# A change to a kernel

A Trainium2 kernel in Tile. Each change is traced through the code before it is run; then its result is given, and at the end why.

## The inputs

From the reference program:

~~~python
D_MODEL = 1024
BATCH = 1
SEQ = 1024
DEPTH = 1
DEC_BATCH = 8
DEC_SEQ = 4
PAST_LEN = 2048
PAGE_SIZE = 128
N_HEADS = 8
QK_NOPE = 64
QK_ROPE = 32
QK_HEAD = QK_NOPE + QK_ROPE
V_HEAD = 64
Q_LORA = 384
KV_LORA = 256
ROPE_THETA = 10000.0
Q_BLOCK = 128
D_CONV = D_MODEL // 2
CONV_WIDTH = 31
D_FF = -(-8 * D_MODEL // (3 * 256)) * 256
D_IN = 2 * D_CONV + Q_LORA + KV_LORA + QK_ROPE + 2 * D_MODEL
EPS = 1e-6
kernel_name = "conformer_conv_mla_gated_hybrid_step"
_drawn_inputs = setup_inputs
def setup_inputs(seed: int = 0) -> dict:
    key = jax.random.key(seed)
    ks = jax.random.split(key, 32)
    n_pages = PAST_LEN // PAGE_SIZE
    n_used = DEC_BATCH * n_pages
    n_phys = n_used + n_used // 4
    f32 = jnp.float32
    def w(k, shape, fan_in):
        return jax.random.normal(k, shape, f32) * (fan_in ** -0.5)
    def gain(k, shape):
        return 1.0 + 0.05 * jax.random.normal(k, shape, f32)
    page_table = jax.random.permutation(ks[5], n_phys)[:n_used].reshape(DEC_BATCH, n_pages).astype(jnp.int32)
    return {
        "x_prompt": jax.random.normal(ks[0], (BATCH, SEQ, D_MODEL), f32),
        "x_sample": jax.random.normal(ks[1], (DEC_BATCH, DEC_SEQ, D_MODEL), f32),
        "cache_kv_latent": jax.random.normal(ks[2], (DEPTH, n_phys, PAGE_SIZE, KV_LORA), f32),
        "cache_k_rope": jax.random.normal(ks[3], (DEPTH, n_phys, PAGE_SIZE, QK_ROPE), f32),
        "state_conv": 0.5 * jax.random.normal(ks[4], (DEPTH, DEC_BATCH, CONV_WIDTH - 1, D_CONV), f32),
        "page_table": page_table,
        "norm_mix_g": gain(ks[6], (DEPTH, D_MODEL)),
        "w_in": w(ks[7], (DEPTH, D_MODEL, D_IN), D_MODEL),
        "q_a_norm_g": gain(ks[8], (DEPTH, Q_LORA)),
        "w_uq": w(ks[9], (DEPTH, Q_LORA, N_HEADS * QK_HEAD), Q_LORA),
        "kv_a_norm_g": gain(ks[10], (DEPTH, KV_LORA)),
        "w_uk": w(ks[11], (DEPTH, KV_LORA, N_HEADS, QK_NOPE), KV_LORA),
        "w_uv": w(ks[12], (DEPTH, KV_LORA, N_HEADS, V_HEAD), KV_LORA),
        "q_norm_g": gain(ks[13], (DEPTH, QK_NOPE + QK_ROPE // 2)),
        "k_norm_g": gain(ks[14], (DEPTH, QK_NOPE + QK_ROPE // 2)),
        "w_o_mla": w(ks[15], (DEPTH, N_HEADS * V_HEAD, D_MODEL), N_HEADS * V_HEAD),
        "conv_w": w(ks[16], (DEPTH, CONV_WIDTH, D_CONV), CONV_WIDTH),
        "conv_b": 0.02 * jax.random.normal(ks[17], (DEPTH, D_CONV), f32),
        "conv_ln_g": gain(ks[18], (DEPTH, D_CONV)),
        "conv_ln_b": 0.02 * jax.random.normal(ks[19], (DEPTH, D_CONV), f32),
        "w_conv_out": w(ks[20], (DEPTH, D_CONV, D_MODEL), D_CONV),
        "w_out": w(ks[21], (DEPTH, D_MODEL, D_MODEL), D_MODEL),
        "norm_ffn_g": gain(ks[22], (DEPTH, D_MODEL)),
        "w_gate": w(ks[23], (DEPTH, D_MODEL, D_FF), D_MODEL),
        "w_up": w(ks[24], (DEPTH, D_MODEL, D_FF), D_MODEL),
        "w_down": w(ks[25], (DEPTH, D_FF, D_MODEL), D_FF),
    }
def setup_inputs(seed=0):
    import zlib
    import numpy as np
    out = dict(_drawn_inputs(seed))
    spreads = {}
    factors = {'cache_kv_latent': 2.683,
     'cache_k_rope': 5.086,
     'q_a_norm_g': 8.0,
     'q_norm_g': 8.0,
     'k_norm_g': 8.0,
     'conv_b': 4.168,
     'conv_ln_g': 2.938,
     'conv_ln_b': 8.0}
    for name, (base, spread) in spreads.items():
        noise = np.random.default_rng([zlib.crc32(name.encode()), seed]).standard_normal(out[name].shape)
        drawn = base * np.exp(spread * noise) if base else spread * noise
        out[name] = __import__('jax').numpy.asarray(drawn.astype(out[name].dtype))
    for name, factor in factors.items():
        out[name] = (out[name] * factor).astype(out[name].dtype)
    return out
~~~

## The kernel

This version passes the check below. Parts that the changes do not touch are left out, as marked.

~~~python
import math
from contextlib import ExitStack
import numpy as np
import concourse.bass as bass
import concourse.tile as tile
from concourse import bass_isa, mybir
from concourse.masks import make_identity
F32 = mybir.dt.float32
F32R = mybir.dt.float32r
I32 = mybir.dt.int32
AF = mybir.ActivationFunctionType
ALU = mybir.AluOpType
AX = mybir.AxisListType
PSUM = bass.MemoryType.PSUM
DRAM = bass.MemoryType.DRAM
P = 128
DM = 1024
NP_ = 1024
NS = 32
T = NP_ + NS
CH = 352
NCH = 3
NT = 9
H = 8
DN, DR, DH, DV = 64, 32, 96, 64
QL, KL = 384, 256
DC = 512
# ... lines 28 to 33 left out
NB, TN, NPG, PG = 8, 4, 16, 128
def f(ap):
    return ap.bitcast(F32)
def build(tc, a, o, upto="Z", dbg=None):
    nc = tc.nc
    live = []
    V, S, G, TE, SP = nc.vector, nc.scalar, nc.gpsimd, nc.tensor, nc.sync
    ctx = ExitStack()
    def pool(name, bufs=1, side="left", space=None):
# ... lines 43 to 51 left out
    def mm3(out, ks, lhs, rhs, first=True, last=True):
        n = 3 * len(ks)
        i = 0
        for k in ks:
            lh, ll = lhs(k)
            rh, rl = rhs(k)
            for l, r in ((lh, rh), (lh, rl), (ll, rh)):
                TE.matmul(out, l, r, start=first and i == 0, stop=last and i == n - 1)
                i += 1
    def split(hi, lo, src, eng=None):
        S.copy(hi, src)
        (eng or V).tensor_tensor(out=lo, in0=src, in1=f(hi), op=ALU.subtract)
# ... lines 64 to 66 left out
    ident = cp.tile([P, P], F32, name="ident")
    make_identity(nc, ident)
# ... lines 69 to 76 left out
    sg_d = dr.tile([16, P, T], F32, name="sg_d")
# ... lines 78 to 80 left out
    cc = ctp.tile([P, NT, DR], F32, name="cc")
    ss = ctp.tile([P, NT, DR], F32, name="ss")
    pe_all = ctp.tile([P, NT, DR], F32, name="pe_all")
    G.memset(pe_all, 0.0)
    wp = pool("wp")
    def wload(wpool, src, kb, n, eng=None, bufs=2, rbufs=2):
        wr = wpool.tile([P, DM], F32, tag="wr", name="wr", bufs=rbufs)
        SP.dma_start(wr[:, :kb * n].rearrange("p (k c) -> p k c", k=kb), src.rearrange("(k p) c -> p k c", p=P))
        wh = wpool.tile([P, DM], F32R, tag="wh", name="wh", bufs=bufs)
        wl = wpool.tile([P, DM], F32R, tag="wl", name="wl", bufs=bufs)
        split(wh[:, :kb * n], wl[:, :kb * n], wr[:, :kb * n], eng)
        return [w[:, :kb * n].rearrange("p (k c) -> p k c", k=kb) for w in (wh, wl)]
    def tmm1(ps, w, kb, c0, xh, xl, q, bufs=8):
        pt = ps.tile([P, 512], F32, tag="s", name="ps", bufs=bufs)
        mm3(pt[:, :CH], range(kb), lambda k: (w[0][:, k, c0:c0 + P], w[1][:, k, c0:c0 + P]),
            lambda k: (xh[:, k, q * CH:(q + 1) * CH], xl[:, k, q * CH:(q + 1) * CH]))
        return pt
    def tmm(ps, w, kb, c0, xh, xl):
        return [tmm1(ps, w, kb, c0, xh, xl, q) for q in range(NCH)]
    usp = pool("usp", side="right")
    us = usp.tile([P, 4, NB, 34], F32, name="us")
    cw = usp.tile([P, 4, CW], F32, name="cw")
    hp = pool("hp", side="right")
    hTh = hp.tile([P, 8, T], F32R, name="hTh")
    hTl = hp.tile([P, 8, T], F32R, name="hTl")
    pa = pool("pa", side="right")
    psa = pool("psa", space=PSUM)
    gbc = pa.tile([P, DM], F32, name="gbc")
    gqa = pa.tile([P, QL], F32, name="gqa")
    gkv = pa.tile([P, KL], F32, name="gkv")
    vec = pa.tile([20, P], F32, name="vec")
    w6h = pa.tile([P, 8, 672], F32R, name="w6h")
    w6l = pa.tile([P, 8, 672], F32R, name="w6l")
    xts = []
    def load_x(i):
        xt = pa.tile([P, DM], F32, tag="xt", name="xt", bufs=3)
        if i < 8:
            SP.dma_start(xt, a["x_prompt"][0, i * P:(i + 1) * P, :])
        else:
            SP.dma_start(xt[:NS], a["x_sample"].rearrange("b t d -> (b t) d"))
        xts.append(xt)
    def front(i):
        n, t0, xt = tok(i), i * P, xts[i]
        st = pa.tile([P, 4], F32, tag="st", name="st", bufs=3)
        xs = pa.tile([P, DM], F32, tag="xs", name="xs", bufs=2)
# ... lines 126 to 132 stand in the diff
                TE.transpose(pt[:, j, :n], xs[:n, (hf * 4 + j) * P:(hf * 4 + j + 1) * P], ident[:n, :n])
            split(hTh[:, hf * 4:hf * 4 + 4, t0:t0 + n], hTl[:, hf * 4:hf * 4 + 4, t0:t0 + n], pt[:, :, :n])
    cns = {}
    def mid(i):
        n, t0 = tok(i), i * P
        pd = psa.tile([P, 2, 512], F32, tag="d", name="pd", bufs=2)
        for bk, c0, w in ((0, 0, 384), (1, 384, 288)):
            mm3(pd[:n, bk, :w], range(8),
                lambda k: (hTh[:, k, t0:t0 + n], hTl[:, k, t0:t0 + n]),
                lambda k: (w6h[:, k, c0:c0 + w], w6l[:, k, c0:c0 + w]))
        st2 = pa.tile([P, 8], F32, tag="st2", name="st2", bufs=3)
        jk2 = pa.tile([P, QL], F32, tag="jk2", name="jk2", bufs=2)
        S.activation(jk2[:n], pd[:n, 0, :QL], AF.Square, accum_out=st2[:n, 0:1])
        S.activation(jk2[:n, :KL], pd[:n, 1, :KL], AF.Square, accum_out=st2[:n, 1:2])
        V.tensor_scalar(out=st2[:n, 2:3], in0=st2[:n, 0:1], scalar1=1.0 / QL, scalar2=EPS, op0=ALU.mult, op1=ALU.add)
        V.tensor_scalar(out=st2[:n, 3:4], in0=st2[:n, 1:2], scalar1=1.0 / KL, scalar2=EPS, op0=ALU.mult, op1=ALU.add)
        G.tensor_tensor(out=st2[:n, 4:6], in0=st2[:n, 2:4], in1=nhalf[:n, 0:2], op=ALU.pow)
        cn = pa.tile([P, 640], F32, tag="cn", name="cn", bufs=2)
        V.scalar_tensor_tensor(out=cn[:n, :QL], in0=pd[:n, 0, :QL], scalar=st2[:n, 4:5], in1=gqa[:n], op0=ALU.mult, op1=ALU.mult)
        V.scalar_tensor_tensor(out=cn[:n, QL:], in0=pd[:n, 1, :KL], scalar=st2[:n, 5:6], in1=gkv[:n], op0=ALU.mult, op1=ALU.mult)
        pr = pa.tile([P, 3, DR], F32, tag="pr", name="pr", bufs=2)
        S.copy(pr[:n, 0, :], pd[:n, 1, KL:KL + DR])
        G.tensor_tensor(out=pr[:n, 1, :], in0=pr[:n, 0, :], in1=cc[:n, i, :], op=ALU.mult)
        G.tensor_tensor(out=pr[:n, 2, 0:16], in0=pr[:n, 0, 16:32], in1=ss[:n, i, 0:16], op=ALU.mult)
        G.tensor_tensor(out=pr[:n, 2, 16:32], in0=pr[:n, 0, 0:16], in1=ss[:n, i, 16:32], op=ALU.mult)
        G.tensor_tensor(out=pe_all[:n, i, :], in0=pr[:n, 1, :], in1=pr[:n, 2, :], op=ALU.add)
        if i < 8:
            SP.dma_start(o["kvp"][0, 0, t0:t0 + n, :], cn[:n, QL:])
            SP.dma_start(o["krp"][0, 0, t0:t0 + n, :], pe_all[:n, i, :])
        else:
            SP.dma_start(o["kvs"].rearrange("l b t c -> (l b t) c"), cn[:n, QL:])
            SP.dma_start(o["krs"].rearrange("l b t c -> (l b t) c"), pe_all[:n, i, :])
            V.tensor_copy(csn, cn[:n, QL:])
        cns[i] = cn
    def back(i):
        n, t0, cn = tok(i), i * P, cns[i]
        p3 = psa.tile([P, 4, P], F32, tag="u", name="p3", bufs=2)
        p2 = psa.tile([P, 4, P], F32, tag="u", name="p2", bufs=2)
        for j in range(3):
            TE.transpose(p3[:, j, :n], cn[:n, j * P:(j + 1) * P], ident[:n, :n])
        for j in range(2):
            TE.transpose(p2[:, j, :n], cn[:n, (3 + j) * P:(4 + j) * P], ident[:n, :n])
        S.copy(cT[:, 0:3, t0:t0 + n], p3[:, 0:3, :n])
# ... lines 176 to 197 stand in the diff
    SP.dma_start(ss, a["ss"])
    SP.dma_start(vec[0:4], a["conv_b"][0].rearrange("(k p) -> k p", p=P))
    SP.dma_start(vec[4:8], a["conv_ln_g"][0].rearrange("(k p) -> k p", p=P))
    SP.dma_start(vec[8:12], a["conv_ln_b"][0].rearrange("(k p) -> k p", p=P))
    SP.dma_start(vec[12:20], a["norm_ffn_g"][0].rearrange("(k p) -> k p", p=P))
    cwn = wp.tile([P, DM], F32, tag="wr", name="cwn", bufs=2)[:CW, :DC]
    hist = wp.tile([P, DM], F32, tag="wr", name="hist", bufs=2)[:120].rearrange("p (g c) -> p g c", g=2)
# ... lines 205 to 211 stand in the diff
        if i + 2 < NT:
            front(i + 2)
        if i > 0:
            back(i - 1)
        if i == 4:
            pv = psa.tile([P, 512], F32, tag="u", name="pv", bufs=2)
            TE.transpose(pv[:, 0:20], vec, ident[:20, :20])
            S.copy(gsm, pv[:, 0:20])
            pw = psa.tile([P, 512], F32, tag="u", name="pw", bufs=2)
            for c in range(4):
                TE.transpose(pw[:, c * P:c * P + CW], cwn[:, c * P:(c + 1) * P], ident[:CW, :CW])
            S.copy(cw, pw.rearrange("p (c j) -> p c j", c=4)[:, :, :CW])
        if i == 5:
            for c in range(4):
                ph = psa.tile([P, 512], F32, tag="u", name="phi", bufs=2)
                for g in range(2):
# ... lines 228 to 234 stand in the diff
    def next_w():
        k = len(wq)
        if k < len(wcols):
# ... lines 238 to 244 stand in the diff
        return
    cvp = pool("cvp")
    cvh = cvp.tile([P, 4, T], F32R, name="cvh")
    cvl = cvp.tile([P, 4, T], F32R, name="cvl")
    pb = pool("pb", side="right")
    psb = pool("psb", space=PSUM)
    y = pb.tile([P, 4, T], F32, name="y")
    ups = {}
    def glu(c):
        pA = tmm(psb, next_w(), 8, 0, hTh, hTl)
        pG = tmm(psb, next_w(), 8, 0, hTh, hTl)
# ... lines 256 to 258 left out
        for q in range(NCH):
            sg = pb.tile([P, CH], F32, tag="sg", name="sg", bufs=2)
            S.activation(sg, pG[q][:, :CH], AF.Sigmoid)
            m = min(CH, NP_ - q * CH)
            V.tensor_tensor(up[:, 30 + q * CH:30 + q * CH + m], pA[q][:, :m], sg[:, :m], ALU.mult)
            if m < CH:
                V.tensor_tensor(us[:, c, :, 30:34], pA[q][:, m:CH].rearrange("p (b t) -> p b t", b=NB),
                                sg[:, m:CH].rearrange("p (b t) -> p b t", b=NB), ALU.mult)
    def gate(m):
        pg = tmm(psb, next_w(), 8, 0, hTh, hTl)
        sg = pb.tile([P, T], F32, tag="sgo", name="sgo", bufs=2)
        for q in range(NCH):
            S.activation(sg[:, q * CH:(q + 1) * CH], pg[q][:, :CH], AF.Sigmoid)
        SP.dma_start(sg_d[m], sg)
    def conv_steps():
        for c in range(4):
# ... lines 275 to 282 left out
            ysm = pb.tile([P, NB, TN], F32, tag="ysm", name="ysm", bufs=1)
            for t2 in range(2):
                prod = pb.tile([P, NB, 2, CW], F32, tag="prod", name="prod", bufs=1)
                for t in range(2):
                    G.tensor_tensor(out=prod[:, :, t, :], in0=us[:, c, :, 2 * t2 + t:2 * t2 + t + CW],
                                    in1=cw[:, c, :].unsqueeze(1).to_broadcast([P, NB, CW]), op=ALU.mult)
# ... lines 289 to 292 left out
            TE.transpose(pcs[:30, 0:P], up[:, NP_:NP_ + 30], ident)
            un = pb.tile([P, NS], F32, tag="un", name="un", bufs=1)
            G.tensor_copy(un.rearrange("p (b t) -> p b t", b=NB), us[:, c, :, 30:34])
            TE.transpose(pcs[:NS, P:2 * P], un, ident)
# ... lines 297 to 303 left out
    def adv(k):
        for _ in range(k):
            next(conv, None)
    ones = pb.tile([P, P], F32, name="ones")
    G.memset(ones, 1.0 / DC)
    lnp, lns = {}, {}
    def ln_add(q, x):
        s1 = pb.tile([P, CH], F32, tag="s1", name="s1", bufs=3)
        s2 = pb.tile([P, CH], F32, tag="s2", name="s2", bufs=1)
# ... lines 313 to 316 left out
    def ln_mm(q):
        lnp[q] = psb.tile([P, 512], F32, tag="s", name="ps", bufs=8)
        TE.matmul(lnp[q][:, :CH], ones, lns[q], start=True, stop=True)
    def ln_a(q):
        ln_add(q, [y[:, c, q * CH:(q + 1) * CH] for c in range(4)])
    def ln_b(q):
        cs = slice(q * CH, (q + 1) * CH)
        V.tensor_tensor(y[:, :, cs], y[:, :, cs], lnp[q][:, :CH].unsqueeze(1).to_broadcast([P, 4, CH]), ALU.subtract)
        sqa = pb.tile([P, 2, CH], F32, tag="sgo", name="sqa", bufs=2)
        sqb = pb.tile([P, 2, CH], F32, tag="sgo", name="sqb", bufs=2)
# ... lines 327 to 329 left out
    def ln_c(q):
        cs = slice(q * CH, (q + 1) * CH)
        v = pb.tile([P, CH], F32, tag="s2", name="s2", bufs=1)
        V.tensor_scalar(out=v, in0=lnp[q][:, :CH], scalar1=EPS, scalar2=None, op0=ALU.add)
        r = pb.tile([P, CH], F32, tag="rq_r", name="rq_r", bufs=1)
        t = pb.tile([P, CH], F32, tag="rq_t", name="rq_t", bufs=1)
        S.activation(t, v, AF.Sqrt)
        V.reciprocal(r, t)
        V.tensor_tensor(t, r, r, ALU.mult)
        V.tensor_tensor(t, t, v, ALU.mult)
        V.tensor_scalar(out=t, in0=t, scalar1=-0.5, scalar2=1.5, op0=ALU.mult, op1=ALU.add)
        V.tensor_tensor(r, r, t, ALU.mult)
        V.tensor_tensor(y[:, :, cs], y[:, :, cs], r.unsqueeze(1).to_broadcast([P, 4, CH]), ALU.mult)
# ... lines 343 to 356 stand in the diff
    g(9)
# ... lines 358 to 364 stand in the diff
        ln_a(q)
    g()
    for q in range(NCH):
        ln_mm(q)
    g()
    for q in range(NCH):
        ln_b(q)
    g()
    g()
    for q in range(NCH):
        ln_mm(q)
    g()
    for q in range(NCH):
        ln_c(q)
    g()
    w_c = [wload(wp, a["w_conv_out"][0, :, 0:2 * P], 4, 2 * P, G)]
    g()
    psb.release()
    pb.release()
    hp.release()
    usp.release()
# ... lines 386 to 390 left out
    sN = fpre.tile([P, 264], F32, tag="f2", name="sN")[:NS, 0:256].rearrange("p (b h t) -> p b h t", b=NB, h=H)
    idx = fpre.tile([P, NB], I32, name="idx")
    idx2 = fpre.tile([P, 2, NB], I32, name="idx2")
    qkv = pool("qkv", side="right")
    qn = qkv.tile([P, 8, H, DH], F32, name="qn")
    kn = qkv.tile([P, 8, H, DH], F32, name="kn")
    vhl = qkv.tile([P, 8, H, 2, DV], F32R, name="vhl")
    dq = pool("dq", side="right")
    def wnat(dp, src, kb, n, name):
        wh = dp.tile([P, kb, n], F32R, name=name + "h")
        wl = dp.tile([P, kb, n], F32R, name=name + "l")
        for k in range(kb):
            m = n if n <= 512 else n // 2
            for c0 in range(0, n, m):
                wr = dq.tile([P, 512], F32, tag="wnr", name="wnr", bufs=2)
                SP.dma_start(wr[:, :m], src[k * P:(k + 1) * P, c0:c0 + m])
                split(wh[:, k, c0:c0 + m], wl[:, k, c0:c0 + m], wr[:, :m], G)
        return wh, wl
    cqs = {}
    def d_splitq(i):
# ... lines 411 to 413 left out
        split(ch[:, :, :n], cl[:, :, :n], cT[:, 0:3, t0:t0 + n])
# ... lines 415 to 418 left out
    def c_in():
        m, q = divmod(len(sgs), NCH)
        sgs.append(pc.tile([P, CH], F32, tag="sgi", name="sgi", bufs=6))
        SP.dma_start(sgs[-1], sg_d[m, :, q * CH:(q + 1) * CH])
    for _ in range(4):
        c_in()
    for m2 in range(4):
        if m2 < 3:
            w_c.append(wload(wp, a["w_conv_out"][0, :, (m2 + 1) * 2 * P:(m2 + 2) * 2 * P], 4, 2 * P, G))
# ... lines 428 to 432 left out
        for e in range(2):
            m = 2 * m2 + e
            for q in range(NCH):
                pq = tmm1(psc, w_c[m2], 4, e * P, cvh, cvl, q)
                sg = sgs[NCH * m + q]
                V.tensor_tensor(sg, pq[:, :CH], sg, ALU.mult)
                if len(sgs) < 8 * NCH:
                    c_in()
                SP.dma_start(m1_d[m, :, q * CH:(q + 1) * CH], sg)
# ... lines 442 to 444 left out
    wp.release()
# ... lines 446 to 449 left out
    wuk = wnat(pd_, a["w_uk"][0].rearrange("c h d -> c (h d)"), 2, H * DN, "wuk")
# ... lines 451 to 456 left out
    V.scalar_tensor_tensor(out=gq, in0=gq, scalar=-SCALE, in1=gk, op0=ALU.mult, op1=ALU.mult)
    pe2 = pd_.tile([P, NT], F32, name="pe2")
    pes = pd_.tile([P, NT, DR], F32, name="pes")
    S.activation(pes, pe_all, AF.Square)
# ... lines 461 to 466 left out
    pts = pd_.tile([P, NB], I32, name="pts")
    for pg in range(NPG):
        SP.dma_start(pts[8 * pg:8 * pg + 8, :], a["page_table"][:, pg].partition_broadcast(8))
    sub = pd_.tile([P, NB], I32, name="sub")
    G.iota(sub, pattern=[[0, NB]], base=0, channel_multiplier=1)
    V.tensor_single_scalar(sub, sub, 7, op=ALU.bitwise_and)
    V.scalar_tensor_tensor(out=idx, in0=pts, scalar=8.0, in1=sub, op0=ALU.mult, op1=ALU.add)
    V.tensor_scalar(out=idx2[:, 0], in0=idx, scalar1=2.0, scalar2=None, op0=ALU.mult)
    V.tensor_scalar(out=idx2[:, 1], in0=idx, scalar1=2.0, scalar2=1.0, op0=ALU.mult, op1=ALU.add)
    def d_split(i):
# ... lines 477 to 479 left out
        if i < 8:
            split(ckh[:, :, t0:t0 + n], ckl[:, :, t0:t0 + n], cT[:, 3:5, t0:t0 + n])
    pks, sts = {}, {}
    def d_qk(i):
        n, t0 = tok(i), i * P
        ch, cl = cqs[i]
        st = sts[i] = pd_.tile([P, 3, 2, H], F32, tag="std", name="std", bufs=3)
        if i < 8:
            pk = pks[i] = psd.tile([P, 512], F32, tag="s", name="pk", bufs=4)
            mm3(pk[:n], range(2), lambda k: (ckh[:, k, t0:t0 + n], ckl[:, k, t0:t0 + n]),
                lambda k: (wuk[0][:, k, :], wuk[1][:, k, :]))
        pq = psd.tile([P, 2, 512], F32, tag="d", name="pq", bufs=2)
        for bk in range(2):
            mm3(pq[:n, bk, :384], range(3), lambda k: (ch[:, k, :n], cl[:, k, :n]),
                lambda k: (wuq[0][:, k, bk * 384:(bk + 1) * 384], wuq[1][:, k, bk * 384:(bk + 1) * 384]))
        if i < 8:
            sk = pd_.tile([P, H, DH], F32, tag="sqd", name="skd", bufs=2)
            S.activation(sk[:, :, 0:DN], pk.rearrange("p (h d) -> p h d", h=H), AF.Square)
            S.copy(kn[:, i, :, 0:DN], pk.rearrange("p (h d) -> p h d", h=H))
            V.tensor_reduce(st[:, 0, 1], sk[:, :, 0:DN], AX.X, ALU.add)
            V.tensor_scalar(out=st[:, 1, 1], in0=st[:, 0, 1], scalar1=pe2[:, i:i + 1], scalar2=1.0 / DH, op0=ALU.add, op1=ALU.mult)
            V.tensor_scalar(out=st[:, 1, 1], in0=st[:, 1, 1], scalar1=EPS, scalar2=None, op0=ALU.add)
# ... lines 502 to 505 left out
        V.tensor_reduce(st[:n, 0, 0], sq[:n], AX.X, ALU.add)
        r1 = pd_.tile([P, 2, H, DR], F32, tag="r1", name="r1", bufs=2)
        G.tensor_tensor(out=r1[:n, 0], in0=qt[:n, :, DN:], in1=cc[:n, i, :].unsqueeze(1).to_broadcast([n, H, DR]), op=ALU.mult)
        G.tensor_tensor(out=r1[:n, 1, :, 0:16], in0=qt[:n, :, DN + 16:], in1=ss[:n, i, 0:16].unsqueeze(1).to_broadcast([n, H, 16]), op=ALU.mult)
        G.tensor_tensor(out=r1[:n, 1, :, 16:32], in0=qt[:n, :, DN:DN + 16], in1=ss[:n, i, 16:32].unsqueeze(1).to_broadcast([n, H, 16]), op=ALU.mult)
        G.tensor_tensor(out=qt[:n, :, DN:], in0=r1[:n, 0], in1=r1[:n, 1], op=ALU.add)
    def d_sq(i):
        n = tok(i)
        st = sts[i]
        qt = qn[:, i] if i < 8 else qs
        V.tensor_scalar(out=st[:n, 1, 0], in0=st[:n, 0, 0], scalar1=1.0 / DH, scalar2=EPS, op0=ALU.mult, op1=ALU.add)
        nh = 2 if i < 8 else 1
        S.activation(st[:n, 0, 0:nh], st[:n, 1, 0:nh], AF.Sqrt)
    def d_post(i):
        n = tok(i)
        st = sts[i]
        qt = qn[:, i] if i < 8 else qs
        nh = 2 if i < 8 else 1
        v, t, r = (st[:n, z, 0:nh] for z in (1, 0, 2))
        V.reciprocal(r, t)
        V.scalar_tensor_tensor(out=t, in0=r, scalar=-0.5, in1=r, op0=ALU.mult, op1=ALU.mult)
        V.tensor_tensor(t, t, v, ALU.mult)
        V.scalar_tensor_tensor(out=r, in0=t, scalar=1.5, in1=r, op0=ALU.add, op1=ALU.mult)
        V.tensor_tensor(qt[:n], qt[:n], st[:n, 2, 0].unsqueeze(2).to_broadcast([n, H, DH]), ALU.mult)
        if i == 8:
            V.tensor_tensor(qs, qs, gq[:n].unsqueeze(1).to_broadcast([n, H, DH]), ALU.mult)
            return
        G.tensor_tensor(out=kn[:, i, :, 0:DN], in0=kn[:, i, :, 0:DN],
                        in1=st[:, 2, 1].unsqueeze(2).to_broadcast([P, H, DN]), op=ALU.mult)
        G.tensor_tensor(out=kn[:, i, :, DN:], in0=pe_all[:, i, :].unsqueeze(1).to_broadcast([P, H, DR]),
                        in1=st[:, 2, 1].unsqueeze(2).to_broadcast([P, H, DR]), op=ALU.mult)
    def d_v(i):
        t0 = i * P
        pvv = psd.tile([P, 512], F32, tag="s", name="pvv", bufs=4)
        mm3(pvv, range(2), lambda k: (ckh[:, k, t0:t0 + P], ckl[:, k, t0:t0 + P]), lambda k: (wuv[0][:, k, :], wuv[1][:, k, :]))
        split(vhl[:, i, :, 0, :], vhl[:, i, :, 1, :], pvv.rearrange("p (h d) -> p h d", h=H))
    def s_prep():
        qsn = pd_.tile([NS, H, DN], F32, name="qsn")
        G.tensor_copy(qsn, qs[:, :, 0:DN])
        qrp = pd_.tile([NS, H, 4, DR], F32, name="qrp")
        V.tensor_copy(qrp, qs[:, :, DN:].unsqueeze(2).to_broadcast([NS, H, 4, DR]))
        wukT = pd_.tile([P, 4, KL], F32, name="wukT")
        for p in range(4):
            pt = psd.tile([P, 512], F32, tag="s", name="ptw", bufs=4)
            for k in range(2):
                TE.transpose(pt[:, k * P:(k + 1) * P], wukr[:, k, p * P:(p + 1) * P], ident)
# ... lines 552 to 554 left out
        pt = psd.tile([P, 512], F32, tag="s", name="ptq", bufs=4)
        for p in range(4):
            TE.transpose(pt[:, p * NS:(p + 1) * NS], qsn[:, 2 * p:2 * p + 2, :].rearrange("p h d -> p (h d)"), ident[:NS, :NS])
        for e in range(2):
            ps4 = pt[e * DN:(e + 1) * DN, 0:P].rearrange("p (c q) -> p c q", c=4)
            S.copy(qsT[e * DN:(e + 1) * DN, :, e, :], ps4)
        pq = psd.tile([P, 512], F32, tag="s", name="pqp", bufs=4)
        for h in range(H):
            TE.transpose(pq[:, h * NS:(h + 1) * NS], qrp[:, h].rearrange("p j r -> p (j r)"), ident[:NS, :NS])
        V.tensor_copy(qpe, pq[:, 0:256].rearrange("p (h q) -> p h q", h=H))
        pq = psd.tile([P, 512], F32, tag="s", name="pqa", bufs=4)
        for k in range(2):
            for p in range(4):
                TE.matmul(pq[:, k * 256 + p * 64:k * 256 + (p + 1) * 64], wukT[:, p, k * P:(k + 1) * P],
                          qsT[:, p].rearrange("p e q -> p (e q)"), start=True, stop=True)
        V.tensor_copy(qab.rearrange("p k h q -> p (k h q)"), pq)
    def s_new():
        peTn = pd_.tile([DR, NS], F32, name="peTn")
        pt = psd.tile([P, 512], F32, tag="s", name="ptn", bufs=4)
        TE.transpose(pt[:DR, :NS], pe_all[:NS, 8, :], ident[:NS, :NS])
        S.copy(peTn, pt[:DR, :NS])
        mN = pd_.tile([NS, NS], F32, name="mN")
        G.memset(mN, 0.0)
        G.affine_select(out=mN, in_=mN, compare_op=ALU.is_ge, fill=-BIG, base=0, pattern=[[1, NS]], channel_multiplier=-1)
        G.affine_select(out=mN.rearrange("p (b t) -> p b t", b=NB), in_=mN.rearrange("p (b t) -> p b t", b=NB),
                        compare_op=ALU.is_ge, fill=-BIG, base=0, pattern=[[-4, NB], [0, TN]], channel_multiplier=1)
        pkn = psd.tile([P, 2, 512], F32, tag="d", name="pkn", bufs=2)
        for k in range(2):
            TE.matmul(pkn[:NS, 0, :], csT[:, k, :], wukr[:, k, :], start=(k == 0), stop=(k == 1))
        for k in range(2):
            TE.matmul(pkn[:NS, 1, :256], csT[:, k, :], qab[:, k].rearrange("p h q -> p (h q)"), start=(k == 0), stop=False)
        TE.matmul(pkn[:NS, 1, :256], peTn, qpe[:DR].rearrange("p h q -> p (h q)"), start=False, stop=True)
        sqn = pd_.tile([NS, H, DN], F32, name="sqn")
# ... lines 588 to 590 left out
        pen2 = pd_.tile([NS, DR], F32, name="pen2")
        pen1 = pd_.tile([NS, 1], F32, name="pen1")
        S.activation(pen2, pe_all[:NS, 8, :], AF.Square, accum_out=pen1)
        V.tensor_scalar(out=sn[:, 1], in0=sn[:, 0], scalar1=pen1, scalar2=1.0 / DH, op0=ALU.add, op1=ALU.mult)
        V.tensor_scalar(out=sn[:, 1], in0=sn[:, 1], scalar1=EPS, scalar2=None, op0=ALU.add)
        G.tensor_tensor(out=sn[:, 2], in0=sn[:, 1], in1=nhalf[:NS, 0:H], op=ALU.pow)
        sN1 = pd_.tile([NS, H, NS], F32, name="sN1")
        V.tensor_tensor(sN1, pkn[:NS, 1, :256].rearrange("p (h q) -> p h q", h=H), sn[:, 2].unsqueeze(2).to_broadcast([NS, H, NS]), ALU.mult)
        V.tensor_tensor(sN1, mN.unsqueeze(1).to_broadcast([NS, H, NS]), sN1, ALU.subtract)
        V.tensor_copy(sN.rearrange("p b h t -> p h b t"), sN1.rearrange("p h (b t) -> p h b t", b=NB))
    seq = [8] + list(range(8))
    d_split(seq[0])
    d_split(seq[1])
    d_qk(seq[0])
    for n_ in range(1, NT):
        if n_ + 1 < NT:
            d_split(seq[n_ + 1])
        d_qk(seq[n_])
        d_sq(seq[n_ - 1])
        if n_ > 1:
            d_post(seq[n_ - 2])
        if n_ > 4:
            d_v(n_ - 5)
        if n_ == 3:
            s_prep()
        if n_ == 4:
            s_new()
        if n_ == 2:
            pgq = psd.tile([P, 512], F32, tag="s", name="pgq", bufs=4)
            TE.transpose(pgq[:DH, 0:P], gq, ident)
            S.copy(gqT, pgq[:DH, 0:1])
    d_post(seq[-2])
    d_v(4)
    d_sq(seq[-1])
    d_v(5)
    d_post(seq[-1])
    d_v(6)
    d_v(7)
    psd.release()
    pd_.release()
    dq.release()
    ctp.release()
    if stop("D"):
        return
    atp = pool("atp")
    att = atp.tile([P, 4, NP_], F32, name="att")
    pfx = pool("pfx")
    craw0 = pfx.tile([P, 8, KL], F32, name="craw0")
    peN0 = pfx.tile([P, NPG, DR], F32, name="peN0")
# ... lines 640 to 645 left out
    pse = pool("pse", space=PSUM)
    mask = pe_.tile([P, NP_], F32, name="mask")
    G.memset(mask[:, NP_ - P:], 0.0)
    G.affine_select(out=mask[:, NP_ - P:], in_=mask[:, NP_ - P:], compare_op=ALU.is_ge, fill=BIG, base=0, pattern=[[-1, P]], channel_multiplier=1)
    G.memset(mask[:, 0:NP_ - P], 0.0)
    sq_ = {b: {} for b in range(NB)}
    def f_rope(b, t):
        sq_[b]["peN"] = t
        G.indirect_dma_start(out=t.rearrange("p g r -> p (g r)"), out_offset=None, in_=rop_v,
                             in_offset=bass.IndirectOffsetOnAxis(ap=idx[:, b:b + 1], axis=0))
    def f_lat(b, e, t):
        G.indirect_dma_start(out=t.rearrange("p g c -> p (g c)"), out_offset=None, in_=lat_v,
                             in_offset=bass.IndirectOffsetOnAxis(ap=idx2[:, e, b:b + 1], axis=0))
        sq_[b].setdefault("cr", []).append(t)
    def f_panel(b):
        c0 = 272 * (b % 2)
        qsrc = qab.rearrange("p k h (b t) -> p (k h) b t", b=NB)[:, :, b, :].rearrange("p (g h) t -> p g h t", h=4)
# ... lines 663 to 679 left out
    def e_prep(h, w, g_):
        src, nm = ((qn, "q"), (kn, "k"))[w]
        th = pe_.tile([DH, 512], F32R, tag=nm + "h", name=nm + "h", bufs=2 + w)
        tl = pe_.tile([DH, 512], F32R, tag=nm + "l", name=nm + "l", bufs=2 + w)
        pt = pse.tile([P, 4, P], F32, tag="t", name="pt", bufs=3)
        for j in range(4):
            TE.transpose(pt[:DH, j, :], src[:, g_ * 4 + j, h, :], ident)
        pp = pt[:DH].rearrange("p j q -> p (j q)")
        if w:
            split(th, tl, pp)
# ... lines 690 to 694 left out
    def e_score(h, i):
        qh, ql = qks[h, 0, i // 4]
        n = P * (i + 1)
        ps_ = pse.tile([P, NP_], F32, tag="S", name="ps_", bufs=2)
        qc = slice(i % 4 * P, (i % 4 + 1) * P)
        for g_ in range(i // 4 + 1):
# ... lines 701 to 703 left out
            TE.matmul(d, qh[:, qc], kh[:, :m], start=True, stop=False)
            TE.matmul(d, qh[:, qc], kl[:, :m], start=False, stop=False)
            TE.matmul(d, ql[:, qc], kh[:, :m], start=False, stop=True)
        st = pe_.tile([P, 3], F32, tag="ste", name="ste", bufs=6)
        sm = pe_.tile([P, NP_], F32, tag="sm", name="sm", bufs=2)
        V.tensor_tensor_reduce(out=sm[:, :n], in0=ps_[:, :n], in1=mask[:, NP_ - n:], scale=1.0, scalar=BIG,
                               op0=ALU.add, op1=ALU.min, accum_out=st[:, 0:1])
        pr = pe_.tile([P, NP_], F32, tag="pr", name="pr", bufs=5)
        S.activation(pr[:, :n], sm[:, :n], AF.Exp, scale=-1.0, bias=st[:, 0:1], accum_out=st[:, 1:2])
        V.reciprocal(st[:, 2:3], st[:, 1:2])
        G.tensor_tensor(out=pr[:, :n], in0=pr[:, :n], in1=st[:, 2:3].to_broadcast([P, n]), op=ALU.mult)
        prs[h, i] = pr
    def e_trans(h, i):
# ... lines 717 to 726 left out
        for j0 in range(0, i + 1, 4):
            gn = min(4, i + 1 - j0)
            pt = pse.tile([P, 4, P], F32, tag="t", name="pt", bufs=3)
            for j in range(gn):
                TE.transpose(pt[:, j, :], pr[:, (j0 + j) * P:(j0 + j + 1) * P], ident)
            split(PTh[:, j0:j0 + gn, e * P:(e + 1) * P], PTl[:, j0:j0 + gn, e * P:(e + 1) * P], pt[:, :gn, :])
    def e_pv(h, c):
        PTh, PTl = pts_[h, c]
        po = pse.tile([P, 512], F32, tag="o", name="po", bufs=1)
        nj = 2 * c + 2
        order = [0, nj - 1] + list(range(1, nj - 1))
        for x, j in enumerate(order):
            qs_ = slice(P if j == nj - 1 and c else 0, 256)
            hi = (po[:, qs_], vhl[:, j, h].rearrange("p a d -> p (a d)"), PTh[:, j, qs_])
            lo = (po[:DV, qs_], vhl[:, j, h, 0, :], PTl[:, j, qs_])
            for z, (d, l, r) in enumerate((lo, hi) if x else (hi, lo)):
                TE.matmul(d, l, r, start=(x == 0 and z == 0), stop=(x == nj - 1 and z == 1))
        to = pe_.tile([DV, 256], F32, tag="to", name="to", bufs=2)
        S.copy(to, po[DV:P, 0:256])
        b = (h % 2) * DV
        V.tensor_tensor(att[b:b + DV, h // 2, c * 256:(c + 1) * 256], po[:DV, 0:256], to, ALU.add)
    flat = [(h, i) for h in range(H) for i in range(8)]
    AH = 4
    e_prep(0, 0, 0)
    e_prep(0, 1, 0)
    for n_ in range(AH):
        e_score(*flat[n_])
    e_prep(0, 0, 1)
    e_prep(0, 1, 1)
    ahead = {1: (0, 0), 2: (1, 0), 3: (1, 1), 4: (0, 1)}
    PA, LA, BA = 40, 40, 44
    for n_, (h, i) in enumerate(flat):
        f_first(n_)
        if i in ahead and h + 1 < H:
            e_prep(h + 1, *ahead[i])
        if n_ + AH < len(flat):
            e_score(*flat[n_ + AH])
        e_trans(h, i)
        if n_ > 1 and i % 2 == 1:
            ph, pi = flat[n_ - 2]
            e_pv(ph, pi // 2)
    e_pv(H - 1, 3)
    pse.release()
# ... lines 770 to 782 left out
    psf = pool("psf", space=PSUM)
    peN1 = pfM.tile([P, NPG, DR], F32, name="peN1")
# ... lines 785 to 792 left out
    def f_nat(b, e):
        s = sq_[b]
# ... lines 795 to 799 left out
        for g_ in range(2):
            gs = slice(4 * g_, 4 * g_ + 4)
            G.tensor_tensor(out=nh[:, gs], in0=craw[:, gs], in1=zero.unsqueeze(1).to_broadcast([P, 4, KL]), op=ALU.add)
            G.tensor_tensor(out=nl[:, gs], in0=craw[:, gs], in1=f(nh[:, gs]), op=ALU.subtract)
        s.setdefault("nat", []).extend([(nh[:, j], nl[:, j], P) for j in range(8)])
    def f_bd(b, eng):
        bdh = pfS.tile([P, 4, NS], F32R, tag="bdh", name="bdh", bufs=2)
        bdl = pfS.tile([P, 4, NS], F32R, tag="bdl", name="bdl", bufs=2)
        qb = qpe.rearrange("p h (b t) -> p b h t", b=NB)[:, b]
        for j in range(4):
            js = slice(32 * j, 32 * j + 32)
# ... lines 811 to 813 left out
        sq_[b]["bd"] = (bdh, bdl)
    def f_pe(b):
        s = sq_[b]
        peN = s["peN"]
        pes = pfT.tile([P, NPG, DR], F32, tag="pes", name="pesf", bufs=1)
# ... lines 819 to 822 left out
        pt = psf.tile([P, 512], F32, tag="t", name="ptp", bufs=2)
        for g_ in range(4):
            TE.transpose(pt[:, g_ * P:(g_ + 1) * P], peN[:, 4 * g_:4 * g_ + 4, :].rearrange("p g r -> p (g r)"), ident)
        pth = pfT.tile([P, 512], F32R, tag="pth", name="pth", bufs=1)
        ptl = pfT.tile([P, 512], F32R, tag="ptl", name="ptl", bufs=1)
        split(pth, ptl, pt)
        s["pt"] = (pth, ptl)
    def f_pe2(b):
        s = sq_[b]
        pth, ptl = s["pt"]
        bh, bl = [t.rearrange("p j q -> p (j q)") for t in s["bd"]]
        pt = psf.tile([P, 512], F32, tag="t", name="ptp2", bufs=2)
        for g_ in range(4):
            d = slice(g_ * P, (g_ + 1) * P)
            TE.matmul(pt[:, d], pth[:, d], bh, start=True, stop=False)
            TE.matmul(pt[:, d], pth[:, d], bl, start=False, stop=False)
            TE.matmul(pt[:, d], ptl[:, d], bh, start=False, stop=True)
        S.copy(s["spe"].rearrange("p g q -> p (g q)"), pt)
    def f_tr(b, pg):
        s = sq_[b]
        cr = s["cr"][pg // 8][:, pg % 8]
        pt = psf.tile([P, 512], F32, tag="t", name="ptc", bufs=2)
        for k in range(2):
            TE.transpose(pt[:, k * P:(k + 1) * P], cr[:, k * P:(k + 1) * P], ident)
        ch = pfM.tile([P, 2, P], F32R, tag="cTh", name="cTh", bufs=4)
        cl = pfM.tile([P, 2, P], F32R, tag="cTl", name="cTl", bufs=4)
        split(ch.rearrange("p k t -> p (k t)"), cl.rearrange("p k t -> p (k t)"), pt[:, 0:256])
        s["T", pg] = (ch, cl)
    def f_mm(b, pg):
        s = sq_[b]
# ... lines 853 to 857 left out
        pp = psf.tile([P, 2, 512], F32, tag="d", name="pp", bufs=2)
        pc = slice(16 * z, 16 * z + 272)
        for g_ in range(2):
            mm3(pp[:, g_, :272], range(2), lambda k: (ch[:, k, :], cl[:, k, :]),
                lambda k: (panh[:, k, g_, pc], panl[:, k, g_, pc]))
        sq = pfM.tile([P, 2, 256], F32, tag="sqf", name="sqf", bufs=2)
        wc, qc = slice(16 - 16 * z, 272 - 16 * z), slice(256 * z, 256 * z + 16)
# ... lines 865 to 867 left out
        V.tensor_reduce(s["ssq"][:, pg, :], sq.rearrange("p g (h d) -> p (g h) d", d=DN), AX.X, ALU.add)
    def f_norm(b, p0, p1):
        s = sq_[b]
        n = p1 - p0
        ssq, sraw = s["ssq"][:, p0:p1], s["sraw"][:, p0:p1]
        V.tensor_tensor(ssq, ssq, s["pe2"][:, p0:p1].unsqueeze(2).to_broadcast([P, n, H]), ALU.add)
        V.tensor_scalar(out=ssq, in0=ssq, scalar1=1.0 / DH, scalar2=EPS, op0=ALU.mult, op1=ALU.add)
# ... lines 875 to 879 left out
        V.scalar_tensor_tensor(out=rt, in0=rr, scalar=-0.5, in1=rr, op0=ALU.mult, op1=ALU.mult)
        V.tensor_tensor(rt, rt, ssf, ALU.mult)
        V.scalar_tensor_tensor(out=rr, in0=rt, scalar=1.5, in1=rr, op0=ALU.add, op1=ALU.mult)
# ... lines 883 to 888 left out
        V.scalar_tensor_tensor(out=sa[:, p0:p1, :].rearrange("p g (h t) -> p (g h) t", t=TN),
                               in0=sraw.rearrange("p g (h t) -> p (g h) t", t=TN), scalar=-1.0,
                               in1=rr.unsqueeze(2).to_broadcast([P, n * H, TN]), op0=ALU.mult, op1=ALU.mult)
# ... lines 892 to 895 left out
    def f_soft(b, parts=((0, NPG + 1),)):
        s = sq_[b]
        sa, mx = s["sa"], s["mx"]
        G.partition_all_reduce(mx[:, 1, :], mx[:, 0, :], P, bass_isa.ReduceOp.max)
        phl = pfB.tile([P, NPG + 1, 2, NS], F32R, tag="phl", name="phl", bufs=2)
        for p0, p1 in parts:
            sp = sa[:, p0:p1]
            V.tensor_tensor(sp, sp, mx[:, 1, :].unsqueeze(1).to_broadcast([P, p1 - p0, NS]), ALU.subtract)
            S.activation(sp, sp, AF.Exp)
            S.copy(phl[:, p0:p1, 0, :], sp)
            V.tensor_tensor(phl[:, p0:p1, 1, :], sp, f(phl[:, p0:p1, 0, :]), ALU.subtract)
        s["sump"] = pfB.tile([P, NS], F32, tag="sump", name="sump", bufs=2)
        V.tensor_reduce(s["sump"], sa.rearrange("p g q -> p q g"), AX.X, ALU.add)
        s["phl"] = phl
    def f_pv(b, part=None):
        s = sq_[b]
        phl = s["phl"]
        if part != 1:
            s["po"] = psf.tile([P, 512], F32, tag="o", name="po", bufs=2)
        po = s["po"]
        pages = list(enumerate(s["nat"] + [(cnh, cnl, NS)]))
        for pg, (nh, nl, kk) in pages if part is None else (pages[:8], pages[8:])[part]:
            hi = (po[:64, 0:256], phl[:kk, pg].rearrange("p a q -> p (a q)"), nh)
            lo = (po[:32, 0:256], phl[:kk, pg, 0, :], nl)
            for z, (d, l, r) in enumerate((hi, lo) if pg == 0 else (lo, hi)):
                TE.matmul(d, l, r, start=(pg == 0 and z == 0), stop=(pg == NPG and z == 1))
        if part == 0:
            return
        TE.matmul(po[:32, 256:258], s["sump"], one2, start=True, stop=True)
        ri = pfB.tile([NS, 1], F32, tag="ri", name="ri", bufs=2)
        V.reciprocal(ri, po[:32, 256:257])
        to = pfT.tile([P, NPG, DR], F32, tag="pes", name="tof", bufs=1).rearrange("p g r -> p (g r)")[:NS, 0:KL]
        S.copy(to, po[32:64, 0:256])
        V.tensor_tensor(to, po[:32, 0:256], to, ALU.add)
        bs = (b % 4) * 32
        V.tensor_scalar(out=olat[bs:bs + 32, b // 4, :], in0=to, scalar1=ri, scalar2=None, op0=ALU.mult)
# ... lines 932 to 937 left out
    split(cnh, cnl, csn)
    xts = {}
    def x_load(i, z):
        xt = craws[z].rearrange("p (e t) c -> p e (t c)", e=2)
        if i < 8:
            SP.dma_start(xt, a["x_prompt"][0, i * P:(i + 2) * P, :].rearrange("(e p) d -> p e d", p=P))
        else:
            SP.dma_start(xt[:NS, 0], a["x_sample"].rearrange("b t d -> (b t) d"))
        xts[i], xts[i + 1] = xt[:, 0], xt[:, 1]
    XV = (5, 7)
    def x_tr(i):
        n = tok(i)
        pt = psf.tile([P, 2, 512], F32, tag="d", name="ptx", bufs=2)
        for j in range(8):
            TE.transpose(pt[:, j // 4, (j % 4) * P:(j % 4) * P + n], xts[i][:n, j * P:(j + 1) * P], ident[:n, :n])
        (V.tensor_copy if i in XV else S.copy)(xT[:, :, i * P:i * P + n], pt.rearrange("p g (j q) -> p (g j) q", j=4)[:, :, :n])
# ... lines 954 to 959 left out
    flat = [(b, pg) for b in range(NB) for pg in range(NPG)]
    FL0, FL1 = 1, 5
    for n_, (b, pg) in enumerate(flat):
# ... lines 963 to 967 left out
        if pg == FL0 and b + 1 < NB:
            f_rope(b + 1, (peN0, peN1)[(b + 1) % 2])
            f_lat(b + 1, 0, craws[(2 * b + 2) % 3])
        if pg == FL1 and b + 1 < NB:
            f_lat(b + 1, 1, craws[(2 * b + 3) % 3])
        if pg == 12 and b > 0:
            f_pv(b - 1, 0 if b == NB - 1 else None)
        if b + 1 < NB:
# ... lines 976 to 1001 left out
    f_norm(NB - 1, 12, NPG)
    f_soft(NB - 1, ((0, 8), (8, NPG + 1)))
    for i in range(4):
        x_tr(i)
        if i % 2:
            x_load(6 + i - 1, 1 + i // 2)
    f_pv(NB - 2, 1)
    wo0 = []
    for e in range(2):
        ws = [t.rearrange("p (k c) -> p k c", k=4) for t in whl()]
        split(ws[0], ws[1], wor[e], G)
        wo0.append(ws)
    for i in range(4, 8):
        x_tr(i)
    f_pv(NB - 1)
    x_tr(8)
    for g_ in range(2):
        pt = psf.tile([P, 512], F32, tag="o", name="pto", bufs=2)
        for k in range(2):
            TE.transpose(pt[:, k * P:(k + 1) * P], olat[:, g_, k * P:(k + 1) * P], ident)
        for k in range(2):
            (S.copy, V.tensor_copy)[k](oT[:, k, :, g_ * 16:(g_ + 1) * 16].rearrange("p h (b t) -> p h b t", t=TN),
                                       pt[:, k * P:(k + 1) * P].rearrange("p (b h t) -> p h b t", h=H, t=TN))
    for e in range(2):
        pt = psf.tile([P, 512], F32, tag="o", name="pff", bufs=2)
        for c in range(4):
            h = 2 * c + e
            for k in range(2):
                TE.matmul(pt[:DV, c * NS:(c + 1) * NS], wuvr[:, k, h * DV:(h + 1) * DV], oT[:, k, h, :], start=(k == 0), stop=(k == 1))
        S.copy(attS[e * DV:(e + 1) * DV], pt[:DV, 0:P].rearrange("p (c q) -> p c q", c=4))
    psf.release()
# ... lines 1033 to 1052 left out
    def rawtile():
        nraw[0] += 1
        if nraw[0] % 8 == 0:
            return fpre.tile([P, 512], F32, tag="f0", name="wr")
        return wf.tile([P, 512], F32, tag="wr", name="wr", bufs=7)
# ... lines 1058 to 1061 left out
        for n_ in range(4):
# ... lines 1063 to 1093 left out
    def pieces(t):
        if isinstance(t, list):
            ps = [(x[:, 0:2 * P], slice(2 * P * n_, 2 * P * (n_ + 1))) for n_, x in enumerate(t)]
        elif len(t.shape) == 3:
            ps = [(t[:, n_], slice(2 * P * n_, 2 * P * (n_ + 1))) for n_ in range(2)]
        else:
            return [(t, slice(0, 4 * P))], [t[:, k * P:(k + 1) * P] for k in range(4)]
        return ps, [ps[k // 2][0][:, k % 2 * P:(k % 2 + 1) * P] for k in range(4)]
    def issue(n_):
        while len(ops_) <= min(n_, len(oseq) - 1):
# ... lines 1104 to 1110 left out
            for (h_, c), (l_, _) in zip(hp_, lp_):
# ... lines 1112 to 1115 left out
        n_ = opos[u, x]
# ... lines 1117 to 1121 left out
    def g_in(m):
        sg = pg_.tile([P, T], F32, tag="sgm", name="sgm", bufs=2)
        SP.dma_start(sg, sg_d[8 + m])
        mo = pg_.tile([P, T], F32, tag="mom", name="mom", bufs=2)
        SP.dma_start(mo, m1_d[m])
        gin[m] = (sg, mo)
    def mla(g_):
        mgh, mgl = mgs[g_] = [pgm.tile([P, 2, T], F32R, tag=t, name=t, bufs=2) for t in ("mgh", "mgl")]
        for e in range(2):
            m = 2 * g_ + e
            sg, mo = gin[m]
            for q in range(NCH):
                cs = slice(q * CH, (q + 1) * CH)
                pq = tmm1(psg, wom[g_], 4, e * P, ath, atl, q) if g_ else tmm1(psg, wo0[e], 4, 0, ath, atl, q)
                V.tensor_tensor(sg[:, cs], pq[:, :CH], sg[:, cs], ALU.mult)
                V.tensor_tensor(mo[:, cs], sg[:, cs], mo[:, cs], ALU.add)
                split(mgh[:, e, cs], mgl[:, e, cs], mo[:, cs])
            if m + 2 < 8:
                g_in(m + 2)
    def rmm(pt, w, mo, rhs, first=True, last=True):
# ... lines 1142 to 1170 left out
    for n_ in (2, 3):
        place[("o", 2), n_] = lambda n_=n_: [B[5][:, n_ - 2, 2 * z:2 * z + 2, CQ:CQ + 2 * P] for z in range(2)]
    for n_ in range(4):
# ... lines 1174 to 1182 left out
    for n_ in (1, 2, 3, 5, 6, 7):
        B[n_] = h2p.tile([P, 2, 4, HT], F32R, name=f"b{n_}")
    pn = pool("pn")
    SUB = 88
# ... lines 1187 to 1204 left out
    def norm_b(c):
# ... lines 1206 to 1209 left out
        st = pn.tile([SUB, 2, 3], F32, tag="nst", name="nst", bufs=2)
        V.tensor_scalar(out=st[:, 0], in0=pm[:SUB, 0:6].rearrange("p (j z) -> p j z", z=2)[:, :, 0], scalar1=-2.0 / DM, scalar2=EPS, op0=ALU.mult, op1=ALU.add)
        G.tensor_tensor(out=st[:, 1], in0=st[:, 0], in1=nhalf[:SUB, 0:3], op=ALU.pow)
# ... lines 1213 to 1268 left out
        V.tensor_tensor(out=t, in0=h2_, in1=l2_, op=ALU.add)
        G.tensor_tensor(out=t, in0=t, in1=l21, op=ALU.subtract)
        G.tensor_tensor(out=t, in0=t, in1=h21, op=ALU.subtract)
        S.copy(hi, t)
        V.tensor_tensor(out=lo, in0=t, in1=f(hi), op=ALU.subtract)
    def go(w, n):
        for _ in range(n):
# ... lines 1276 to 1327 left out
        pt = bank()[:, :CQ]
# ... lines 1329 to 1364 left out
        pt = bank()[:, :CQ]
# ... lines 1366 to 1400 left out
        for n_ in ORDER:
# ... lines 1402 to 1411 left out
        pt = bank()
# ... lines 1413 to 1482 left out
~~~

## The check

Each version is built for the chip and then run in the instruction-level simulator with its race detector on. The run must end, and the outputs must be finite and agree with the reference within bounds. A version can fail by a data race, a semaphore race, a deadlock, NaN or inf, wrong values, a read of memory that it has not written, or a refusal by the build. The simulator fills memory that was never written with NaN and refuses most reads of bytes that still belong to an earlier tile. Tile gives a tile its slot at its first write; tiles of one tag take their slots in the order in which the code first writes them, while other ready work may be reordered; a deadlock over slots is found when the kernel is built.

## Change 1, to the kernel above

~~~diff
--- before.py
+++ after.py
@@ -126,7 +126,8 @@
         S.activation(xs[:n], xt[:n], AF.Square, accum_out=st[:n, 0:1])
         V.tensor_scalar(out=st[:n, 1:2], in0=st[:n, 0:1], scalar1=1.0 / DM, scalar2=EPS, op0=ALU.mult, op1=ALU.add)
         G.tensor_tensor(out=st[:n, 2:3], in0=st[:n, 1:2], in1=nhalf[:n, 0:1], op=ALU.pow)
-        V.scalar_tensor_tensor(out=xs[:n], in0=xt[:n], scalar=st[:n, 2:3], in1=gbc[:n], op0=ALU.mult, op1=ALU.mult)
+        for c in ((slice(0, 512), slice(512, DM)) if i < 9 else (slice(0, DM),)):
+            V.scalar_tensor_tensor(out=xs[:n, c], in0=xt[:n, c], scalar=st[:n, 2:3], in1=gbc[:n, c], op0=ALU.mult, op1=ALU.mult)
         for hf in range(2):
             pt = psa.tile([P, 4, P], F32, tag="t", name="pt", bufs=2)
             for j in range(4):
@@ -176,22 +177,30 @@
         S.copy(cT[:, 3:5, t0:t0 + n], p2[:, 0:2, :n])
         if i == 8:
             S.copy(csT, p2[:, 0:2, :n])
+    pw = psa.tile([P, 4, P], F32, tag="u", name="pw", bufs=2)
+    for _ in range(20):
+        TE.matmul(pw[:, 0], ident, ident, start=True, stop=True)
     load_x(0)
     SP.dma_start(gbc, a["norm_mix_g"][0].partition_broadcast(P))
     def load_w6(k):
-        wr = wp.tile([P, DM], F32, tag="wr", name="w6r", bufs=2)[:, :672]
+        if k in (0, 1, 4):
+            wr = wp.tile([P, DM], F32, tag="wr", name="w6r", bufs=2)[:, :672]
+        else:
+            wr = pa.tile([P, 672], F32, tag="w6r", name="w6r", bufs=3)
         SP.dma_start(wr, a["w_in"][0, k * P:(k + 1) * P, 1024:1696])
-        split(w6h[:, k, :], w6l[:, k, :], wr)
+        split(w6h[:, k, :], w6l[:, k, :], wr, V)
     load_w6(0)
+    front(0)
     load_w6(1)
+    load_w6(2)
+    load_w6(3)
+    load_w6(4)
     load_x(1)
-    front(0)
-    for k in range(2, 5):
-        load_w6(k)
+    load_w6(5)
+    load_w6(6)
+    load_w6(7)
+    front(1)
     load_x(2)
-    front(1)
-    for k in range(5, 8):
-        load_w6(k)
     SP.dma_start(gqa, a["q_a_norm_g"][0].partition_broadcast(P))
     SP.dma_start(gkv, a["kv_a_norm_g"][0].partition_broadcast(P))
     SP.dma_start(cc, a["cc"])
@@ -205,7 +214,7 @@
     SP.dma_start(cwn, a["conv_w"][0])
     SP.dma_start(hist, a["state_conv"][0].rearrange("(g b) j c -> (b j) g c", g=2))
     SP.dma_start(o["css"][0, :, 0:26, :], a["state_conv"][0, :, 4:30, :])
-    for i in range(NT):
+    for i in range(NT - 1):
         mid(i)
         if i + 3 < NT:
             load_x(i + 3)
@@ -228,7 +237,7 @@
                     TE.transpose(ph[:, g * 120:(g + 1) * 120], hist[:, g, c * P:(c + 1) * P], ident[:120, :120])
                 S.copy(us[:, c, :, 0:30], ph[:, :240].rearrange("p (b j) -> p b j", b=NB))
     win = a["w_in"][0]
-    wcols = [0, DC, P, DC + P, 1696, 1696 + P, 2 * P, DC + 2 * P, 1696 + 2 * P, 1696 + 3 * P, 3 * P, DC + 3 * P]
+    wcols = [1696, 0, DC, P, DC + P, 1696 + P, 2 * P, DC + 2 * P, 1696 + 2 * P, 1696 + 3 * P, 3 * P, DC + 3 * P]
     wcols += [1696 + m * P for m in range(4, 16)]
     wq = [wload(wp, win[:, c0:c0 + P], 8, P) for c0 in wcols[:1]]
     used = []
@@ -238,7 +247,17 @@
             wq.append(wload(wp, win[:, wcols[k]:wcols[k] + P], 8, P, G if k > 2 else None))
         used.append(k)
         return wq[len(used) - 1]
-    back(8)
+    mid(8)
+    back(7)
+    w = next_w()
+    for q in range(NCH):
+        if q == 2:
+            back(8)
+        pt = psa.tile([P, 4, P], F32, tag="t", name="pt", bufs=2).rearrange("p j q -> p (j q)")[:, :CH]
+        mm3(pt, range(8), lambda k: (w[0][:, k], w[1][:, k]), lambda k: (hTh[:, k, q * CH:(q + 1) * CH], hTl[:, k, q * CH:(q + 1) * CH]))
+        sg = pa.tile([P, DM], F32, tag="xt", name="sg", bufs=3)[:, :CH]
+        S.activation(sg, pt, AF.Sigmoid)
+        SP.dma_start(sg_d[0, :, q * CH:(q + 1) * CH], sg)
     psa.release()
     pa.release()
     if stop("A"):
@@ -343,14 +362,13 @@
         for c in range(4):
             S.activation(y[:, c, cs], y[:, c, cs], AF.Silu, scale=gsm[:, 4 + c:5 + c], bias=gsm[:, 8 + c:9 + c])
         split(cvh[:, :, cs], cvl[:, :, cs], y[:, :, cs])
-    gates = iter(range(16))
+    gates = iter(range(1, 16))
     def g(k=0):
         gate(next(gates))
         adv(k)
     glu(0)
     glu(1)
-    adv(18)
-    g(9)
+    adv(27)
     g(9)
     glu(2)
     adv(18)
@@ -358,7 +376,7 @@
     g(9)
     glu(3)
     adv(18)
-    for _ in range(5):
+    for _ in range(4):
         g(9)
     adv(1000)
     for q in range(NCH):
~~~

### Trace

Step 1. The hunks in order.
- `front`: the scaling of `xs` is split into two column halves of 512.
- Prologue: a `pw` tile of PSUM tag "u" with 20 matmuls on `ident`; `load_w6` takes wp tag "wr" for k in (0, 1, 4) and a new pa tag "w6r" (bufs=3) otherwise; `front(0)`, `front(1)` and the loads are reordered.
- Main loop: `range(NT)` becomes `range(NT - 1)`.
- `wcols`: the entry 1696 moves to the head.
- After `next_w`: `mid(8)`, `back(7)`, gate 0 computed inline (PSUM tag "t", SBUF tag "xt", DRAM `sg_d[0]`), with `back(8)` at q == 2.
- `gates` runs over 1..15; `adv(18)` and one `g(9)` become `adv(27)`.
- The loop after `glu(3)` drops from 5 trips to 4.

Step 2. `front`. Does splitting leave a gap in `xs`? The slices are 0:512 and 512:1024, and i < 9 holds for i = 0..8, so every call takes both. `scalar=st[:n, 2:3]` and `gbc[:n, c]` have matching shapes, all in SBUF. The Square wrote all of `xs` as a discard; the two halves overwrite it entirely before the transposes. Closed by the slice tuple itself.

Step 3. Warm-up `pw`. `pw[:, 0]` is [128, 128] F32, 512 bytes of one bank, both operands `ident`, written by `make_identity` earlier. Each has start=True, so each overwrites; nothing reads it. Tag "u" has two slots; `pw` uses one, and the first `p3`/`p2` in `back(0)` come after those matmuls on the tensor engine's in-order queue, where the Trainium skill states that matmuls start and complete in program order. PSUM banks: "t" 2, "d" 2 tiles of two banks, "u" 2, total 8, unchanged.

Step 4. `load_w6` slots. k=0 takes wr slot, k=1 the other, k=4 reuses the first after its split; k=2, 3, 5, 6, 7 run through three "w6r" slots. `cwn` and `hist` take the next two wr slots, as they are written in code order after all eight `load_w6`. Every wait is on a split, which depends only on a DMA. The new tag costs 3 × 2688 = 8064 bytes per partition in `pa`; left-out lines prevent forming a total, so no claim either way. `w6h[:, k, :]` still gets all k = 0..7: 0, 1, 2, 3, 4, 5, 6, 7 are each called once.

Step 5. Order of `front`. `front(0)` needs `load_x(0)` and `gbc`, both issued earlier; `front(1)` needs `xts[1]`, appended by `load_x(1)` ahead of it. `load_x(2)` follows; the loop's `load_x(i + 3)` gives indices 3..8 for i = 0..5. Appends stay in index order.

Step 6. Main loop to i = 7. i=0: `mid(0)`, `load_x(3)`, `front(2)`. i=4: `mid(4)`, `load_x(7)`, `front(6)`, `back(3)`, vec transposes. i=7: `mid(7)`, neither load nor front, `back(6)`. Afterwards `mid(8)`, `back(7)`, later `back(8)`. `front(8)` ran at i=6, so `hTh` columns 1024:1056 exist. `cn` has two slots: `mid(8)` reuses the slot of `cns[6]`, whose last compute reader `back(6)` precedes it in code. No back is lost: 0..6 in the loop, then 7 and 8.

Step 7. Inline gate 0. Before it, `wq` holds one wload of `wcols[0]` = 1696. `next_w` appends `wcols[1]` = 0 and returns `wq[0]`, so `w` is the gate-0 weight. For q = 0, 1, 2 the columns are 0:352, 352:704, 704:1056, all written by `front`. `pt` is [128, 352] F32, 1408 bytes, inside one bank. `sg` takes an "xt" slot; there were nine `xt` tiles and all their `front` readers precede it. Each sigmoid output goes to `sg_d[0, :, q*CH:(q+1)*CH]`. `back(8)` in between uses tag "u" only. `sg_d[0]` is fully written.

Step 8. Does the weight sequence still match its consumers? `glu(0)` takes 0 and DC; `glu(1)` takes P and DC + P; the next `g(9)` takes 1696 + P with gate index 1; `glu(2)` takes 2P, DC + 2P; two `g(9)` take 1696 + 2P and 1696 + 3P with gates 2, 3; `glu(3)` takes 3P, DC + 3P. From there gate m meets 1696 + m·P for m = 4 onwards. Indices and weights agree for as many gates as run.

Step 9. How many gates run? Old count: two `g(9)` before `glu(2)`; two after it (line 357 and the head of the last hunk); five in the loop; then printed `g()` calls: after `ln_a` one, after the first `ln_mm` one, after `ln_b` two, after the second `ln_mm` one, after `ln_c` one, after the `w_c` wload one, making seven. 2 + 2 + 5 + 7 = 16, which agrees with `iter(range(16))`.
New count: one before `glu(2)`, two after it, four in the loop, seven `g()`: 1 + 2 + 4 + 7 = 14. The iterator `range(1, 16)` holds 15 values, 1..15. So gates 1..14 run, and gate 0 runs inline: 15 in total. Two `g(9)` calls were removed for one inline gate. Index 15 is never drawn.

Step 10. Could gate 15 be made elsewhere? `gate` is reached only by `g`, and lines 365 to 385 are printed in full up to `psb.release()`, `pb.release()` and `hp.release()`; the psb and pb pools that `gate` draws on, and `hTh`, end there. The last weight is prefetched but no `next_w` hands it out. No printed line then writes `sg_d[15]`.

Step 11. Is it read? `g_in(m)` does `SP.dma_start(sg, sg_d[8 + m])`, and `mla` calls `g_in(m + 2)` while m + 2 < 8, so m reaches 7 and `sg_d[15]` is loaded. `mla(3)` with e = 1 multiplies `sg[:, cs]` into the output path. The tile `sg_d` as a whole has other writes, but rows [15] have none, so the DMA fetches bytes that hold the NaN fill. Every schedule meets this.

Step 12. Remaining: `conv_steps` is drained by `adv(1000)`, so the smaller `adv` total loses nothing: before it, 27 + 9 + 18 + 9 + 9 + 18 + 4·9 steps, and the rest run there.

Step 13. Weighing: the one certain fault is the load of `sg_d[15]`, never written since the gate count is one short. The added pool space cannot be totalled. The root and first event is the read of unwritten DRAM. The forecast is a failure by reading memory never written, with a NaN report as the nearest alternative.

Verdict before the run: it reads memory that it has not written, or goes out of bounds (chance of passing: 4 in 100).

### Result

The version produced NaN or inf.

~~~text
NonfiniteError: sg_d_72 has 135168 nan elements, 100%
~~~

## Trying a fix

Steps 9 to 11 found this fault. The 135168 NaN elements of `sg_d_72` are 128 × 1056, one whole `[P, T]` slab, which fits `sg_d[15]` loaded by `g_in(7)`. This repair supplies the missing fifteenth `g` call; the shortened `range(4)` loop lost it.

~~~diff
--- before.py
+++ after.py
@@ -377,5 +377,5 @@
     glu(3)
     adv(18)
-    for _ in range(4):
+    for _ in range(5):
         g(9)
     adv(1000)
~~~

Calls of `g` become 1 + 2 + 5 + 7 = 15, which draws gates 1 to 15, and gate 0 is inline. `next_w` is then called 24 times for 24 columns, so the last gate gets the last weight. The convolution steps before `glu(2)`, before `glu(3)` and before `adv(1000)` equal the old counts, and no pool grows. What remains is a fault in the inline gate or the reordered prologue that the NaN report hid, which seems unlikely. Chance of passing: 93 in 100.

The patched version passed the check.

The run confirms that the fifteenth draw removes the NaN; the patched version was not run on a chip. It cures the fault: gate 15 is computed and stored. It gives up the loop's cut from five trips to four and keeps the inline gate 0. A plain `g()` after `adv(1000)` would also supply the draw. That `g_in` is called with 7 rests partly on left-out lines. No hunk was tested alone.

## Why change 1 failed

The rule that decides is the code's own count: each of the 16 slices of `sg_d` that is loaded needs a gate that stores it, and one inline gate pays for one removed draw, not two. Before the change the 16 draws emptied `range(16)`. The check's stated NaN fill turns the missing store into the report. A chip would be harmed too (not run): `mla` multiplies by whatever bytes lie in that slice.

The trace in hindsight. The forecast was right that the version fails and why, but its verdict named another class, a read of unwritten memory, where the run reported NaN. Steps 9 and 11 decided it, and both hold. The ranking in step 13 missed: the check says that never-written memory holds NaN, so for this load of F32 data from DRAM a NaN report was the expected one, not merely the nearest alternative. Step 11 rested partly on left-out calls of `g_in` and `mla`; the report of a full slice supports it. The pool space left open in step 4 raised no refusal of the build, and the patched version, which keeps the weight order of step 8, passed.

To carry over. When a change moves one item of a work list inline and shortens the iterator, count every remaining draw against the items left, and check that each slice a later load reads still has a writer.
